# GELU of the first half of each row times second half

A Trainium2 kernel in Tile, and a series of changes to it. Each change is traced through the code, then its result is given.

The 16384 rows are cut into 16 tiles of 128 partitions by R = 8 rows, and two input buffers x_bufs and two output buffers o_bufs alternate by i % 2. For each step of rows nc.scalar writes the GELU of the first half into o_bufs[k], and nc.vector multiplies it in place by the second half. nc.sync issues the loads and the stores of the last two tiles, and nc.scalar issues the other stores. gelu_done orders each product after its activation, mul_done orders stores and reloads after the products, and ready[k] counts both the stores from o_bufs[k] and the loads into x_bufs[k] before a buffer is used again. The first tile is loaded in two halves on first, and the first and last tiles run in three steps so that their stores start early.

## The reference

~~~python
import numpy as np
from scipy.special import erf
def setup_inputs():
    batch, seq, dim = (32, 512, 2048)
    return {'x': np.random.randn(batch, seq, dim).astype(np.float32)}
def reference(x: np.ndarray) -> np.ndarray:
    half_dim = x.shape[-1] // 2
    x1, x2 = (x[..., :half_dim].copy(), x[..., half_dim:].copy())
    gelu_x1 = 0.5 * x1 * (1 + erf(x1 / np.sqrt(2)))
    return (gelu_x1 * x2).astype(np.float32)
import numpy as _np_drawn
_drawn = setup_inputs
def setup_inputs():
    _np_drawn.random.seed(182683824)
    return _drawn()
~~~

## The kernel

This version passes the check below.

~~~python
from contextlib import ExitStack
import concourse.bass as bass
import concourse.tile as tile
from concourse import bass_utils, mybir
from concourse._compat import with_exitstack
GELU = mybir.ActivationFunctionType.Gelu
@with_exitstack
def kernel_body(
    ctx: ExitStack,
    tc: tile.TileContext,
    x: bass.AP,
    out: bass.AP,
):
    nc = tc.nc
    P = nc.NUM_PARTITIONS
    x_flat = x.flatten_outer_dims()
    out_flat = out.flatten_outer_dims()
    n_rows, dim = x_flat.shape
    half = dim // 2
    R = 8
    x_t = x_flat.rearrange("(n p r) d -> n p r d", p=P, r=R)
    o_t = out_flat.rearrange("(n p r) d -> n p r d", p=P, r=R)
    n_tiles = x_t.shape[0]
    x_bufs = [nc.alloc_sbuf_tensor(f"x{k}_tile", [P, R, dim], x.dtype) for k in range(2)]
    o_bufs = [nc.alloc_sbuf_tensor(f"o{k}_tile", [P, R, half], out.dtype) for k in range(2)]
    first = [nc.alloc_semaphore(f"first{j}") for j in range(2)]
    ready = [nc.alloc_semaphore(f"ready{k}") for k in range(2)]
    gelu_done = nc.alloc_semaphore("gelu_done")
    mul_done = nc.alloc_semaphore("mul_done")
    tail_stored = nc.alloc_semaphore("tail_stored")
    n = {sem.name: 0 for sem in [*first, *ready, gelu_done, mul_done, tail_stored]}
    def counted(ins, sem, by):
        ins.then_inc(sem, by)
        n[sem.name] += by
    def load(i, rows, sem):
        ins = nc.sync.dma_start(out=x_bufs[i % 2][:, rows, :], in_=x_t[i][:, rows, :])
        counted(ins, sem, 16)
        return ins
    def store(queue, i, rows, sem):
        queue.wait_ge(mul_done, n[mul_done.name])
        counted(
            queue.dma_start(out=o_t[i][:, rows, :], in_=o_bufs[i % 2][:, rows, :]), sem, 16
        )
    for ins in (
        load(0, slice(0, 4), first[0]),
        load(0, slice(4, 8), first[1]),
        load(1, slice(0, 8), ready[1]),
    ):
        tc.no_tile_sem_insts.add(ins.ins.name)
    tc.close()
    tc.compile()
    for i in range(n_tiles):
        k = i % 2
        last = i == n_tiles - 1
        pieces = i == 0 or last
        steps = ((0, 2), (2, 4), (4, 8)) if pieces else ((0, 5), (5, 8))
        for lo, hi in steps:
            rows = slice(lo, hi)
            if i == 0 and lo % 4 == 0:
                nc.scalar.wait_ge(first[lo // 4], 16)
            elif lo == 0:
                nc.scalar.wait_ge(ready[k], n[ready[k].name])
            counted(
                nc.scalar.activation(
                    out=o_bufs[k][:, rows, :], in_=x_bufs[k][:, rows, :half], func=GELU
                ),
                gelu_done,
                1,
            )
            nc.vector.wait_ge(gelu_done, n[gelu_done.name])
            counted(
                nc.vector.tensor_mul(
                    out=o_bufs[k][:, rows, :],
                    in0=o_bufs[k][:, rows, :],
                    in1=x_bufs[k][:, rows, half:],
                ),
                mul_done,
                1,
            )
            if pieces and hi % 4 == 0:
                if last:
                    store(nc.sync, i, slice(hi - 4, hi), tail_stored)
                else:
                    store(nc.scalar, i, slice(hi - 4, hi), ready[k])
        if not pieces:
            if i == n_tiles - 2:
                store(nc.sync, i, slice(0, R), tail_stored)
            else:
                store(nc.scalar, i, slice(0, R), ready[k])
        if i + 2 < n_tiles:
            nc.sync.wait_ge(mul_done, n[mul_done.name])
            load(i + 2, slice(0, R), ready[k])
    nc.scalar.drain()
    for sem in (*first, *ready):
        nc.scalar.sem_clear(sem)
    nc.vector.drain()
    nc.vector.sem_clear(gelu_done)
    nc.sync.sem_clear(mul_done)
    nc.sync.wait_ge(tail_stored, n[tail_stored.name]).then_inc(
        tail_stored, -n[tail_stored.name]
    )
_INS = ['x']
_OUTS = [((32, 512, 1024), 'float32')]
def kernel(**inputs):
    import numpy as _np
    import concourse.bacc as _bacc
    import concourse.tile as _tile
    from concourse import mybir as _mybir
    from concourse.bass_utils import run_bass_kernel_spmd as _run
    nc = _bacc.Bacc("TRN2", target_bir_lowering=False, num_devices=1)
    arrays, args = {}, []
    for name in _INS:
        a = _np.ascontiguousarray(inputs[name])
        if a.dtype.kind in "iu":
            a = a.astype(_np.int64)
        arrays[f"in_{name}_dram"] = a
        args.append(nc.dram_tensor(f"in_{name}_dram", a.shape, _mybir.dt.from_np(a.dtype), kind="ExternalInput").ap())
    for i, (shape, dtype) in enumerate(_OUTS):
        dt = _mybir.dt.from_np(_np.dtype(dtype))
        args.append(nc.dram_tensor(f"out_{i}_dram", shape, dt, kind="ExternalOutput").ap())
    with _tile.TileContext(nc) as tc:
        kernel_body(tc, *args)
    r = _run(nc, [arrays], core_ids=[0])
    got = tuple(r.results[0][f"out_{i}_dram"] for i in range(len(_OUTS)))
    return got[0]
~~~

## The check

Each version is built for the chip and then run in the instruction-level simulator with its race detector on. The run must end, and the outputs must be finite and agree with the reference within bounds. A version can fail by a data race (a PSUM bank conflict among them), a semaphore race, a deadlock, NaN or inf, wrong values, a read of memory that it has not written, or a refusal by the build. The simulator fills memory that was never written with NaN and refuses most reads of bytes that still belong to an earlier tile. Tile gives a tile its slot at its first write; tiles of one tag take their slots in the order in which the code first writes them, while other ready work may be reordered; a deadlock over slots is found when the kernel is built.

## Change 1, to the kernel above

~~~diff
--- before.py
+++ after.py
@@ -62,7 +62,7 @@
                 nc.scalar.wait_ge(ready[k], n[ready[k].name])
             counted(
                 nc.scalar.activation(
-                    out=o_bufs[k][:, rows, :], in_=x_bufs[k][:, rows, :half], func=GELU
+                    out=x_bufs[k][:, rows, :half], in_=x_bufs[k][:, rows, :half], func=GELU
                 ),
                 gelu_done,
                 1,
~~~

The activation now writes its result in place over the first half of x_bufs[k], while tensor_mul still reads in0 from o_bufs[k]. Two things are to be checked: whether the rows of o_bufs[k] that tensor_mul reads as in0 have been written with GELU values, and whether the next load into x_bufs[k] is ordered after the activation's in-place write.

`nc.alloc_sbuf_tensor(f"o{k}_tile", ...)` reserves the output buffers and writes nothing into them. The activation was the line that filled `o_bufs[k][:, rows, :]` before the product; it now writes `x_bufs[k][:, rows, :half]`. The one remaining writer of o_bufs is tensor_mul itself, and its in0 reads the same rows that it is about to write.

At i = 0 the first step is rows 0 to 2 with k = 0. nc.scalar waits for first[0], the activation changes x_bufs[0] in place, gelu_done reaches 1, and nc.vector starts its first tensor_mul. Its in0 covers rows 0 and 1 of o0_tile, which no instruction has written, so the read meets memory that was never filled.

The second place is in order. The load into x_bufs[k] follows `nc.sync.wait_ge(mul_done, n[mul_done.name])`, each counted tensor_mul follows its gelu_done wait, and so the in-place writes are finished before the reload. The unwritten read comes at the very first product.

Verdict: it reads memory that it has not written, or goes out of bounds.

Result: the version read memory that it had not written, or went out of bounds.

~~~text
RuntimeError: Attempt to read data for sbuf tensor o0_tile (id: 8) accessed memory that's uninitialized
~~~

## Change 2, to the kernel above

~~~diff
--- before.py
+++ after.py
@@ -21,36 +21,41 @@
     x_t = x_flat.rearrange("(n p r) d -> n p r d", p=P, r=R)
     o_t = out_flat.rearrange("(n p r) d -> n p r d", p=P, r=R)
     n_tiles = x_t.shape[0]
-    x_bufs = [nc.alloc_sbuf_tensor(f"x{k}_tile", [P, R, dim], x.dtype) for k in range(2)]
-    o_bufs = [nc.alloc_sbuf_tensor(f"o{k}_tile", [P, R, half], out.dtype) for k in range(2)]
+    B = 3
+    x_bufs = [nc.alloc_sbuf_tensor(f"x{k}_tile", [P, R, dim], x.dtype) for k in range(B)]
+    o_bufs = [
+        x_bufs[k][:, : R // 2, :].rearrange("p r (h d) -> p (r h) d", h=2) for k in range(B)
+    ]
     first = [nc.alloc_semaphore(f"first{j}") for j in range(2)]
-    ready = [nc.alloc_semaphore(f"ready{k}") for k in range(2)]
+    ready = [nc.alloc_semaphore(f"ready{k}") for k in range(B)]
+    late = nc.alloc_semaphore("late")
     gelu_done = nc.alloc_semaphore("gelu_done")
     mul_done = nc.alloc_semaphore("mul_done")
     tail_stored = nc.alloc_semaphore("tail_stored")
-    n = {sem.name: 0 for sem in [*first, *ready, gelu_done, mul_done, tail_stored]}
+    n = {sem.name: 0 for sem in [*first, *ready, late, gelu_done, mul_done, tail_stored]}
     def counted(ins, sem, by):
         ins.then_inc(sem, by)
         n[sem.name] += by
     def load(i, rows, sem):
-        ins = nc.sync.dma_start(out=x_bufs[i % 2][:, rows, :], in_=x_t[i][:, rows, :])
+        ins = nc.sync.dma_start(out=x_bufs[i % B][:, rows, :], in_=x_t[i][:, rows, :])
         counted(ins, sem, 16)
         return ins
     def store(queue, i, rows, sem):
         queue.wait_ge(mul_done, n[mul_done.name])
         counted(
-            queue.dma_start(out=o_t[i][:, rows, :], in_=o_bufs[i % 2][:, rows, :]), sem, 16
+            queue.dma_start(out=o_t[i][:, rows, :], in_=o_bufs[i % B][:, rows, :]), sem, 16
         )
     for ins in (
         load(0, slice(0, 4), first[0]),
         load(0, slice(4, 8), first[1]),
         load(1, slice(0, 8), ready[1]),
+        load(2, slice(0, 8), ready[2]),
     ):
         tc.no_tile_sem_insts.add(ins.ins.name)
     tc.close()
     tc.compile()
     for i in range(n_tiles):
-        k = i % 2
+        k = i % B
         last = i == n_tiles - 1
         pieces = i == 0 or last
         steps = ((0, 2), (2, 4), (4, 8)) if pieces else ((0, 5), (5, 8))
@@ -60,9 +65,11 @@
                 nc.scalar.wait_ge(first[lo // 4], 16)
             elif lo == 0:
                 nc.scalar.wait_ge(ready[k], n[ready[k].name])
+            if i == B and lo == 5:
+                nc.scalar.wait_ge(late, 16)
             counted(
                 nc.scalar.activation(
-                    out=o_bufs[k][:, rows, :], in_=x_bufs[k][:, rows, :half], func=GELU
+                    out=x_bufs[k][:, rows, :half], in_=x_bufs[k][:, rows, :half], func=GELU
                 ),
                 gelu_done,
                 1,
@@ -71,7 +78,7 @@
             counted(
                 nc.vector.tensor_mul(
                     out=o_bufs[k][:, rows, :],
-                    in0=o_bufs[k][:, rows, :],
+                    in0=x_bufs[k][:, rows, :half],
                     in1=x_bufs[k][:, rows, half:],
                 ),
                 mul_done,
@@ -87,11 +94,14 @@
                 store(nc.sync, i, slice(0, R), tail_stored)
             else:
                 store(nc.scalar, i, slice(0, R), ready[k])
-        if i + 2 < n_tiles:
+        if i == 0:
             nc.sync.wait_ge(mul_done, n[mul_done.name])
-            load(i + 2, slice(0, R), ready[k])
+            load(B, slice(4, R), late)
+        if i + B < n_tiles:
+            nc.sync.wait_ge(ready[k], n[ready[k].name])
+            load(i + B, slice(0, 4 if i == 0 else R), ready[k])
     nc.scalar.drain()
-    for sem in (*first, *ready):
+    for sem in (*first, *ready, late):
         nc.scalar.sem_clear(sem)
     nc.vector.drain()
     nc.vector.sem_clear(gelu_done)
~~~

The change uses three input buffers, runs GELU in place, packs products into o_bufs views of x_bufs, and splits tile 3's load using late. Two things are to be checked: whether each tensor_mul's writes through o_bufs are ordered after the preceding tensor_mul's reads of those bytes, and whether every increment of ready has landed and been waited for before its sem_clear.

o_bufs[k] packs eight rows of 1024 into the first four rows of x_bufs[k], so o row j lies at elements 1024j to 1024j + 1023 of a partition. At tile 0 the first tensor_mul, rows 0 to 2, reads x rows 0 and 1, elements 0 to 4095. The second, rows 2 to 4, writes o rows 2 and 3, elements 2048 to 4095, which is x row 1 of x0_tile. Between the two, nc.vector waits only for gelu_done >= 2, which the second activation raises; that says nothing about the first tensor_mul. The Trainium skill, "VectorE: DVE Perf Modes", calls the drain between vector instructions a start-to-start gap and no data fence, so queue order supplies no synchronization. The write races with the earlier read.

ready holds a second fault. Tile 13's store adds 16 to ready[1], no tile 16 exists to wait for it, and `nc.scalar.drain()` does not wait for a DMA before `sem_clear`. That stands at the kernel's end; the race on x0_tile is met in tile 0.

Verdict: it fails with a data race.

Result: the version failed with a data race.

~~~text
RaceCondition: Single-core race (core 0)
WRITE(x0_tile) without proper synchronization with prior op READ(x0_tile) which is DVE instruction #1, but this WRITE is only synchronized with DVE instructions through #0.
Prior Instruction I-90 : DVE TensorTensor wait:S[gelu_done]>=1 out=[dt.float32@x0_tile_set:[[16384, 128], [1, 2048]]] in=[dt.float32@x0_tile_set:[[16384, 128], [2048, 2], [1, 1024]], dt.float32@x0_tile_set+1024:[[16384, 128], [2048, 2], [1, 1024]]] op=AluOpType.mult  update:S[mul_done]++1
Current Instruction I-93 : DVE TensorTensor wait:S[gelu_done]>=2 out=[dt.float32@x0_tile_set+2048:[[16384, 128], [1, 2048]]] in=[dt.float32@x0_tile_set+4096:[[16384, 128], [2048, 2], [1, 1024]], dt.float32@x0_tile_set+5120:[[16384, 128], [2048, 2], [1, 1024]]] op=AluOpType.mult  update:S[mul_done]++1
~~~

## Change 3, to the kernel above

~~~diff
--- before.py
+++ after.py
@@ -28,7 +28,11 @@
     gelu_done = nc.alloc_semaphore("gelu_done")
     mul_done = nc.alloc_semaphore("mul_done")
     tail_stored = nc.alloc_semaphore("tail_stored")
-    n = {sem.name: 0 for sem in [*first, *ready, gelu_done, mul_done, tail_stored]}
+    stored = [nc.alloc_semaphore(f"stored{k}") for k in range(2)]
+    n = {
+        sem.name: 0
+        for sem in [*first, *ready, *stored, gelu_done, mul_done, tail_stored]
+    }
     def counted(ins, sem, by):
         ins.then_inc(sem, by)
         n[sem.name] += by
@@ -60,6 +64,8 @@
                 nc.scalar.wait_ge(first[lo // 4], 16)
             elif lo == 0:
                 nc.scalar.wait_ge(ready[k], n[ready[k].name])
+            if lo == 0 and n[stored[k].name]:
+                nc.scalar.wait_ge(stored[k], n[stored[k].name])
             counted(
                 nc.scalar.activation(
                     out=o_bufs[k][:, rows, :], in_=x_bufs[k][:, rows, :half], func=GELU
@@ -86,12 +92,12 @@
             if i == n_tiles - 2:
                 store(nc.sync, i, slice(0, R), tail_stored)
             else:
-                store(nc.scalar, i, slice(0, R), ready[k])
+                store(nc.gpsimd, i, slice(0, R), stored[k])
         if i + 2 < n_tiles:
             nc.sync.wait_ge(mul_done, n[mul_done.name])
             load(i + 2, slice(0, R), ready[k])
     nc.scalar.drain()
-    for sem in (*first, *ready):
+    for sem in (*first, *ready, *stored):
         nc.scalar.sem_clear(sem)
     nc.vector.drain()
     nc.vector.sem_clear(gelu_done)
~~~

The whole-tile stores that nc.scalar issued on ready[k] move to nc.gpsimd on new semaphores stored[k], which nc.scalar waits on before a tile's first activation. Two things are to be checked: whether ready[k] and stored[k] together hold back the activation until o_bufs[k] has been stored, and whether stored and mul_done are cleared only after their last increments and waits.

`store(nc.gpsimd, i, slice(0, R), stored[k])` serves tiles 1 to 13, while tile 0's two half stores stay on ready[0]. Before tile 2 the count of stored[0] is 0 and no wait on it is emitted, but ready[0] is awaited at 48: two stores and the load of tile 2. From tile 3 on, new increments of ready[k] are loads, and the added wait names every store recorded on stored[k], including that of tile i - 2. Both waits stand on nc.scalar ahead of the activation that overwrites o_bufs[k].

stored[0] collects six stores, 96, and tile 14 waits for 96. stored[1] collects seven, 112, and tile 15 waits for 112. nc.scalar makes these waits itself and clears afterwards.

nc.gpsimd last waits on mul_done for tile 13's store. stored[1] reaches 112 only through that store; tile 15's activations, products and final nc.sync stores follow, and nc.sync clears mul_done after waiting for the last product.

Verdict: it passes the check.

Result: the version passed the check.

## Change 4, to the kernel above

~~~diff
--- before.py
+++ after.py
@@ -20,6 +20,8 @@
     R = 8
     x_t = x_flat.rearrange("(n p r) d -> n p r d", p=P, r=R)
     o_t = out_flat.rearrange("(n p r) d -> n p r d", p=P, r=R)
+    x_g = x_flat.rearrange("(n j g r) d -> n g j (r d)", j=4, g=P // 4, r=R)
+    o_g = out_flat.rearrange("(n j g r) d -> n g j (r d)", j=4, g=P // 4, r=R)
     n_tiles = x_t.shape[0]
     x_bufs = [nc.alloc_sbuf_tensor(f"x{k}_tile", [P, R, dim], x.dtype) for k in range(2)]
     o_bufs = [nc.alloc_sbuf_tensor(f"o{k}_tile", [P, R, half], out.dtype) for k in range(2)]
@@ -32,15 +34,26 @@
     def counted(ins, sem, by):
         ins.then_inc(sem, by)
         n[sem.name] += by
+    def flat(rows):
+        return rows.rearrange("p r d -> p (r d)")
     def load(i, rows, sem):
-        ins = nc.sync.dma_start(out=x_bufs[i % 2][:, rows, :], in_=x_t[i][:, rows, :])
+        dst = x_bufs[i % 2][:, rows, :]
+        if i == 0:
+            ins = nc.sync.dma_start(out=dst, in_=x_t[i][:, rows, :])
+        else:
+            src = x_g[i][:, :, rows.start * dim : rows.stop * dim]
+            ins = nc.sync.dma_start(out=flat(dst), in_=src)
         counted(ins, sem, 16)
         return ins
     def store(queue, i, rows, sem):
         queue.wait_ge(mul_done, n[mul_done.name])
-        counted(
-            queue.dma_start(out=o_t[i][:, rows, :], in_=o_bufs[i % 2][:, rows, :]), sem, 16
-        )
+        src = o_bufs[i % 2][:, rows, :]
+        if i == 0:
+            ins = queue.dma_start(out=o_t[i][:, rows, :], in_=src)
+        else:
+            dst = o_g[i][:, :, rows.start * half : rows.stop * half]
+            ins = queue.dma_start(out=dst, in_=flat(src))
+        counted(ins, sem, 16)
     for ins in (
         load(0, slice(0, 4), first[0]),
         load(0, slice(4, 8), first[1]),
~~~

Tiles after the first are loaded and stored through x_g and o_g, which assign DRAM rows to partitions in another order with flattened rows. Two things are to be checked: whether load and store apply the same row-to-partition mapping to each tile, and whether the three-dimensional DRAM patterns match the flattened SBUF patterns in element order and extent.

x_g and o_g use one pattern, `"(n j g r) d -> n g j (r d)"` with j = 4, g = 32 and r = 8. In both, tile i takes the same 1024 rows as before, and the pair (g, j) names the block of eight rows at position 32j + g. The SBUF side walks partitions 0 to 127, so block (g, j) goes to partition 4g + j. The load places a block there, the activation and tensor_mul work within a partition, and the store sends partition 4g + j back to block (g, j). Both helpers branch on `i == 0`, so tile 0 keeps x_t and o_t on both sides, and the early load of tile 1 uses x_g as its store uses o_g.

A full load has 32 * 4 * 16384 elements in DRAM and 128 * 16384 in SBUF; a full store has 8192 per partition on either side. Inside a block, (r d) is row-major, as `flat` makes the SBUF rows. Tile 15's half stores take columns 0 to 4096 and 4096 to 8192, matching rows 0 to 4 and 4 to 8. The semaphores and their counts are untouched.

Verdict: it passes the check.

Result: the version passed the check.

## Change 5, on top of change 3

~~~diff
--- before.py
+++ after.py
@@ -64,8 +64,6 @@
                 nc.scalar.wait_ge(first[lo // 4], 16)
             elif lo == 0:
                 nc.scalar.wait_ge(ready[k], n[ready[k].name])
-            if lo == 0 and n[stored[k].name]:
-                nc.scalar.wait_ge(stored[k], n[stored[k].name])
             counted(
                 nc.scalar.activation(
                     out=o_bufs[k][:, rows, :], in_=x_bufs[k][:, rows, :half], func=GELU
@@ -92,12 +90,12 @@
             if i == n_tiles - 2:
                 store(nc.sync, i, slice(0, R), tail_stored)
             else:
-                store(nc.gpsimd, i, slice(0, R), stored[k])
+                store(nc.scalar, i, slice(0, R), ready[k])
         if i + 2 < n_tiles:
             nc.sync.wait_ge(mul_done, n[mul_done.name])
             load(i + 2, slice(0, R), ready[k])
     nc.scalar.drain()
-    for sem in (*first, *ready, *stored):
+    for sem in (*first, *ready):
         nc.scalar.sem_clear(sem)
     nc.vector.drain()
     nc.vector.sem_clear(gelu_done)
~~~

The whole-tile stores return to nc.scalar on ready[k], and the waits on stored and its clears are removed while its allocation stays. Two things are to be checked: whether the wait on ready[k] covers both the store from o_bufs[k] and the load into x_bufs[k], and whether stored remains at zero throughout and needs no clear.

Tiles 1 to 13 store through `store(nc.scalar, i, slice(0, R), ready[k])`, and load(i + 2) adds to the same ready[k]. Tile 2 waits for ready[0] at 48: tile 0's two half stores and the load of tile 2. Tile 3 waits for ready[1] at 48: the load of tile 1, its store, and the load of tile 3. Each later tile raises the count by 32, one store and one load. The awaited value is the full sum recorded for that buffer, so it cannot be reached while either transfer is incomplete, and the activation then finds x_bufs[k] loaded and o_bufs[k] stored.

stored[0] and stored[1] are allocated and entered in n with 0. After this change no `store` call takes them as its semaphore, no wait names them, and the final loop no longer lists them. They stay at zero, so there is nothing to clear.

The last waits are ready[0] at tile 14 and ready[1] at tile 15, both 240, which is every increment; nc.scalar clears them only after that.

Verdict: it passes the check.

Result: the version passed the check.

## Change 6, to the kernel above

~~~diff
--- before.py
+++ after.py
@@ -21,36 +21,41 @@
     x_t = x_flat.rearrange("(n p r) d -> n p r d", p=P, r=R)
     o_t = out_flat.rearrange("(n p r) d -> n p r d", p=P, r=R)
     n_tiles = x_t.shape[0]
-    x_bufs = [nc.alloc_sbuf_tensor(f"x{k}_tile", [P, R, dim], x.dtype) for k in range(2)]
-    o_bufs = [nc.alloc_sbuf_tensor(f"o{k}_tile", [P, R, half], out.dtype) for k in range(2)]
+    B = 3
+    x_bufs = [nc.alloc_sbuf_tensor(f"x{k}_tile", [P, R, dim], x.dtype) for k in range(B)]
+    o_bufs = [
+        x_bufs[k][:, : R // 2, :].rearrange("p r (h d) -> p (r h) d", h=2) for k in range(B)
+    ]
     first = [nc.alloc_semaphore(f"first{j}") for j in range(2)]
-    ready = [nc.alloc_semaphore(f"ready{k}") for k in range(2)]
+    ready = [nc.alloc_semaphore(f"ready{k}") for k in range(B)]
+    late = nc.alloc_semaphore("late")
     gelu_done = nc.alloc_semaphore("gelu_done")
     mul_done = nc.alloc_semaphore("mul_done")
     tail_stored = nc.alloc_semaphore("tail_stored")
-    n = {sem.name: 0 for sem in [*first, *ready, gelu_done, mul_done, tail_stored]}
+    n = {sem.name: 0 for sem in [*first, *ready, late, gelu_done, mul_done, tail_stored]}
     def counted(ins, sem, by):
         ins.then_inc(sem, by)
         n[sem.name] += by
     def load(i, rows, sem):
-        ins = nc.sync.dma_start(out=x_bufs[i % 2][:, rows, :], in_=x_t[i][:, rows, :])
+        ins = nc.sync.dma_start(out=x_bufs[i % B][:, rows, :], in_=x_t[i][:, rows, :])
         counted(ins, sem, 16)
         return ins
     def store(queue, i, rows, sem):
         queue.wait_ge(mul_done, n[mul_done.name])
         counted(
-            queue.dma_start(out=o_t[i][:, rows, :], in_=o_bufs[i % 2][:, rows, :]), sem, 16
+            queue.dma_start(out=o_t[i][:, rows, :], in_=o_bufs[i % B][:, rows, :]), sem, 16
         )
     for ins in (
         load(0, slice(0, 4), first[0]),
         load(0, slice(4, 8), first[1]),
         load(1, slice(0, 8), ready[1]),
+        load(2, slice(0, 8), ready[2]),
     ):
         tc.no_tile_sem_insts.add(ins.ins.name)
     tc.close()
     tc.compile()
     for i in range(n_tiles):
-        k = i % 2
+        k = i % B
         last = i == n_tiles - 1
         pieces = i == 0 or last
         steps = ((0, 2), (2, 4), (4, 8)) if pieces else ((0, 5), (5, 8))
@@ -60,18 +65,22 @@
                 nc.scalar.wait_ge(first[lo // 4], 16)
             elif lo == 0:
                 nc.scalar.wait_ge(ready[k], n[ready[k].name])
+            if i == B and lo == 5:
+                nc.scalar.wait_ge(late, 16)
             counted(
                 nc.scalar.activation(
-                    out=o_bufs[k][:, rows, :], in_=x_bufs[k][:, rows, :half], func=GELU
+                    out=x_bufs[k][:, rows, :half], in_=x_bufs[k][:, rows, :half], func=GELU
                 ),
                 gelu_done,
                 1,
             )
+            if lo:
+                nc.vector.wait_ge(mul_done, n[mul_done.name])
             nc.vector.wait_ge(gelu_done, n[gelu_done.name])
             counted(
                 nc.vector.tensor_mul(
                     out=o_bufs[k][:, rows, :],
-                    in0=o_bufs[k][:, rows, :],
+                    in0=x_bufs[k][:, rows, :half],
                     in1=x_bufs[k][:, rows, half:],
                 ),
                 mul_done,
@@ -87,11 +96,16 @@
                 store(nc.sync, i, slice(0, R), tail_stored)
             else:
                 store(nc.scalar, i, slice(0, R), ready[k])
-        if i + 2 < n_tiles:
+        if i == 0:
             nc.sync.wait_ge(mul_done, n[mul_done.name])
-            load(i + 2, slice(0, R), ready[k])
+            load(B, slice(4, R), late)
+        if i + B < n_tiles:
+            nc.sync.wait_ge(ready[k], n[ready[k].name])
+            load(i + B, slice(0, 4 if i == 0 else R), ready[k])
     nc.scalar.drain()
-    for sem in (*first, *ready):
+    for sem in ready:
+        nc.scalar.wait_ge(sem, n[sem.name])
+    for sem in (*first, *ready, late):
         nc.scalar.sem_clear(sem)
     nc.vector.drain()
     nc.vector.sem_clear(gelu_done)
~~~

The change uses three input buffers with in-place GELU and packed o_bufs views, splits tile 3's load with late, and adds waits on mul_done and ready. Two things are to be checked: whether all rows the (0, 5) activation of tile 3 reads have landed, and whether each tensor_mul's writes through o_bufs spare x_bufs values still to be read.

Tile 3's load comes in two parts on nc.sync: rows 4 to 8 on late, then rows 0 to 4 on ready[0]. Its (0, 5) activation waits for ready[0] at 48, made of tile 0's two stores and the second part, yet it also reads row 4 from the first part. Both parts span 128 partitions, so both use all 16 DMA engines in the same order. The Trainium skill, "DMA: Bandwidth & Descriptors", says an engine's semaphore increment lands only after all its earlier writes, across its queues. Sixteen increments from the second part therefore imply that the first has landed. Rows 5 to 8 are also covered by late.

A product up to row hi writes packed elements below 1024 * hi, while later steps read from 2048 * hi upward. What it overwrites was read by itself earlier in the stream, or by a preceding tensor_mul, and `nc.vector.wait_ge(mul_done, n[mul_done.name])` orders that one.

Reloads of stored rows wait for ready[k], and ready is awaited in full before its clear.

Verdict: it passes the check.

Result: the version passed the check.

## Change 7, on top of change 6

~~~diff
--- before.py
+++ after.py
@@ -28,11 +28,10 @@
     ]
     first = [nc.alloc_semaphore(f"first{j}") for j in range(2)]
     ready = [nc.alloc_semaphore(f"ready{k}") for k in range(B)]
-    late = nc.alloc_semaphore("late")
     gelu_done = nc.alloc_semaphore("gelu_done")
     mul_done = nc.alloc_semaphore("mul_done")
     tail_stored = nc.alloc_semaphore("tail_stored")
-    n = {sem.name: 0 for sem in [*first, *ready, late, gelu_done, mul_done, tail_stored]}
+    n = {sem.name: 0 for sem in [*first, *ready, gelu_done, mul_done, tail_stored]}
     def counted(ins, sem, by):
         ins.then_inc(sem, by)
         n[sem.name] += by
@@ -57,16 +56,13 @@
     for i in range(n_tiles):
         k = i % B
         last = i == n_tiles - 1
-        pieces = i == 0 or last
-        steps = ((0, 2), (2, 4), (4, 8)) if pieces else ((0, 5), (5, 8))
+        steps = ((0, 2), (2, 4), (4, 8)) if i == 0 or last else ((0, 5), (5, 8))
         for lo, hi in steps:
             rows = slice(lo, hi)
             if i == 0 and lo % 4 == 0:
                 nc.scalar.wait_ge(first[lo // 4], 16)
             elif lo == 0:
                 nc.scalar.wait_ge(ready[k], n[ready[k].name])
-            if i == B and lo == 5:
-                nc.scalar.wait_ge(late, 16)
             counted(
                 nc.scalar.activation(
                     out=x_bufs[k][:, rows, :half], in_=x_bufs[k][:, rows, :half], func=GELU
@@ -86,26 +82,20 @@
                 mul_done,
                 1,
             )
-            if pieces and hi % 4 == 0:
-                if last:
-                    store(nc.sync, i, slice(hi - 4, hi), tail_stored)
-                else:
-                    store(nc.scalar, i, slice(hi - 4, hi), ready[k])
-        if not pieces:
+            if last and hi % 4 == 0:
+                store(nc.sync, i, slice(hi - 4, hi), tail_stored)
+        if not last:
             if i == n_tiles - 2:
                 store(nc.sync, i, slice(0, R), tail_stored)
             else:
                 store(nc.scalar, i, slice(0, R), ready[k])
-        if i == 0:
-            nc.sync.wait_ge(mul_done, n[mul_done.name])
-            load(B, slice(4, R), late)
         if i + B < n_tiles:
             nc.sync.wait_ge(ready[k], n[ready[k].name])
-            load(i + B, slice(0, 4 if i == 0 else R), ready[k])
+            load(i + B, slice(0, R), ready[k])
     nc.scalar.drain()
     for sem in ready:
         nc.scalar.wait_ge(sem, n[sem.name])
-    for sem in (*first, *ready, late):
+    for sem in (*first, *ready):
         nc.scalar.sem_clear(sem)
     nc.vector.drain()
     nc.vector.sem_clear(gelu_done)
~~~

The semaphore late and tile 3's split load are removed, and tile 0 is now stored whole after its three steps. Two things are to be checked: whether load(i + B) writes x_bufs[k] only after the store from the aliased o_bufs[k] has finished, and whether the count waited on in ready[k] covers all eight rows that the activations then read.

At i = 0 the whole store reads o_bufs[0], which is x rows 0 to 4, after waiting for mul_done at 3, so all three products are finished. It raises ready[0] to 16. nc.sync then waits for ready[0] at 16 before `load(i + B, slice(0, R), ready[k])` writes x_bufs[0]. Rows 4 to 8 lie outside the stored view, but their last readers are the products that the store itself waited for. For i = 1 the awaited count is 32, load and store of tile 1; every later reload likewise waits for the store just recorded.

The reload is now one transfer of all eight rows. For tile 3 it raises ready[0] to 32, and the first activation waits for 32, so rows 0 to 5 and 5 to 8 have both landed. Tile 4 waits for 48 on ready[1], and tile 2's early load gives its 16 on ready[2].

No wait or clear of late remains. Tile 13's store brings ready[1] to 160, which the final loop awaits before clearing.

Verdict: it passes the check.

Result: the version passed the check.

## Change 8, on top of change 6

~~~diff
--- before.py
+++ after.py
@@ -55,7 +55,7 @@
     tc.close()
     tc.compile()
     for i in range(n_tiles):
-        k = i % B
+        k = i % 2
         last = i == n_tiles - 1
         pieces = i == 0 or last
         steps = ((0, 2), (2, 4), (4, 8)) if pieces else ((0, 5), (5, 8))
@@ -65,7 +65,7 @@
                 nc.scalar.wait_ge(first[lo // 4], 16)
             elif lo == 0:
                 nc.scalar.wait_ge(ready[k], n[ready[k].name])
-            if i == B and lo == 5:
+            if i == B and lo == 0:
                 nc.scalar.wait_ge(late, 16)
             counted(
                 nc.scalar.activation(
~~~

The loop index k becomes i % 2 while load and store still use i % B, and the wait on late moves to the step with lo == 0. Two things are to be checked: whether the activation and tensor_mul work on the buffers that load fills and store reads for tile i, and whether each wait on ready[k] covers the transfers of the buffer then used.

load and store pick their buffer by `i % B`, while the activation, the product and ready[k] now follow `i % 2`. At tile 2, k is 0: the activation works on x_bufs[0], which holds tile 3's rows, and the store sends o_bufs[2], which nothing has processed. The first place is therefore already wrong in value.

The counts show an earlier failure. Tile 1 leaves ready[1] at 48: load 1, store 1 and load 4. Tile 3 has k = 1, so it waits for ready[1] at 48; the moved wait on late passes too. Its store reads o_bufs[0], a view of x0_tile, and raises ready[1] to 64. Tile 4 has k = 0 and waits for ready[0] at 80, built from tile 0's stores, the first rows of load 3, store 2 and load 5. Its activation then writes rows 0 to 5 of x_bufs[0].

nc.scalar has waited for ready[1] only up to 48, so tile 3's store may still be reading x0_tile. This race occurs during the run, before any output is compared.

Verdict: it fails with a data race.

Result: the version failed with a data race.

~~~text
RaceCondition: Single-core race (core 0)
WRITE(x0_tile) without proper synchronization with prior op READ(x0_tile) that updates ready1 to 64, but this WRITE only waited on ready1 >= 48. The prior op is SDMA packets on HWDGE queue of Activation (qActDynamicHW) engines 0,1,2,3,4,5,6,7,8,9,10,11,12,13,14,15 (#4 on engine 0).
Prior Instruction I-142 : ACT DMACopy wait:S[mul_done]>=9 out=[dt.float32@out_0_dram_set+3145728:[[8192, 128], [1, 8192]]] in=[dt.float32@x0_tile_set:[[16384, 128], [1, 8192]]] queue=qActDynamicHW mode=Copy oob_is_err=True cce_op=AluOpType.bypass single_packet=False ant_dge_precooked=True  update:S[ready1]+=16
[cut]
~~~

## Change 9, on top of change 7

~~~diff
--- before.py
+++ after.py
@@ -65,7 +65,7 @@
                 nc.scalar.wait_ge(ready[k], n[ready[k].name])
             counted(
                 nc.scalar.activation(
-                    out=x_bufs[k][:, rows, :half], in_=x_bufs[k][:, rows, :half], func=GELU
+                    out=o_bufs[k][:, rows, :], in_=x_bufs[k][:, rows, :half], func=GELU
                 ),
                 gelu_done,
                 1,
~~~

The activation now writes its result to o_bufs[k], the packed view of x_bufs[k], while tensor_mul still reads in0 from the first half of x_bufs[k]. Two things are to be checked: whether in0 of tensor_mul holds the GELU of the matching rows, and whether the activation's writes through o_bufs[k] leave intact the x_bufs[k] values that later instructions read.

o_bufs[k] row j occupies elements 1024j to 1024j + 1023 of x_bufs[k]. At tile 0 the first activation reads the first halves of x rows 0 and 1, elements 0 to 1023 and 2048 to 3071, and writes o rows 0 and 1, elements 0 to 2047. tensor_mul's in0 for row 1 is elements 2048 to 3071, where this activation put nothing. Row 0's multiplier, elements 1024 to 2047, has been replaced by the GELU of row 1. The values are therefore wrong.

The second activation, rows 2 to 4, writes o rows 2 and 3, elements 2048 to 4095. That covers elements 2048 to 3071 of x0_tile, which the first activation reads. At lo = 2 neither branch emits a wait, so nothing stands between the two on nc.scalar. The Trainium skill, "ScalarE: Activation LUTs", reports that back-to-back activations overlap, so the second may begin before the first has finished.

This unordered write is met at the second step of tile 0, ahead of any comparison of the wrong products.

Verdict: it fails with a data race.

Result: the version failed with a data race.

~~~text
RaceCondition: Single-core race (core 0)
WRITE(x0_tile) without proper synchronization with prior op READ(x0_tile) which is Activation instruction #1, but this WRITE is only synchronized with Activation instructions through #0.
Prior Instruction I-88 : ACT Activation wait:S[first0]>=16 out=[dt.float32@x0_tile_set:[[16384, 128], [1, 2048]]] in=[dt.float32@x0_tile_set:[[16384, 128], [2048, 2], [1, 1024]], 0, 1, 0] func=ActivationFunctionType.Gelu  update:S[gelu_done]++1
Current Instruction I-91 : ACT Activation out=[dt.float32@x0_tile_set+2048:[[16384, 128], [1, 2048]]] in=[dt.float32@x0_tile_set+4096:[[16384, 128], [2048, 2], [1, 1024]], 0, 1, 0] func=ActivationFunctionType.Gelu  update:S[gelu_done]++1
~~~

## Change 10, on top of change 3

~~~diff
--- before.py
+++ after.py
@@ -87,7 +87,7 @@
                 if last:
                     store(nc.sync, i, slice(hi - 4, hi), tail_stored)
                 else:
-                    store(nc.scalar, i, slice(hi - 4, hi), ready[k])
+                    store(nc.gpsimd, i, slice(hi - 4, hi), stored[k])
         if not pieces:
             if i == n_tiles - 2:
                 store(nc.sync, i, slice(0, R), tail_stored)
~~~

Tile 0's two half-tile stores move from nc.scalar on ready[k] to nc.gpsimd on stored[k]. Two things are to be checked: whether the wait on stored[0] before tile 2's first activation covers both half-tile stores from o_bufs[0], and whether the counts waited on in ready[0] match the loads that still increment it.

Tile 0's half stores now each add 16 to stored[0], so its recorded count is 32 when the loop reaches tile 2. The condition `lo == 0 and n[stored[k].name]` then holds, and nc.scalar waits for stored[0] at 32, the sum of both transfers, before the activation overwrites o_bufs[0]. Tile 4 waits for 48, and so on up to 128 at tile 14. stored[1] runs as in the version it starts from, up to 112 at tile 15.

ready[0] keeps only loads. The load of tile 2 raises it to 16, and tile 2 waits for 16; each further even tile adds one load and 16 to the awaited count, ending at 112 for tile 14. Tile 0 itself waits on first, so no wait on ready[0] asks for the stores that moved away.

Every increment of stored and ready has been awaited by nc.scalar when it clears them. nc.gpsimd's waits on mul_done precede its stores, whose completion nc.scalar awaits before the last products, which nc.sync waits for before it clears mul_done.

Verdict: it passes the check.

Result: the version passed the check.

## Change 11, on top of change 10

~~~diff
--- before.py
+++ after.py
@@ -97,10 +97,13 @@
             nc.sync.wait_ge(mul_done, n[mul_done.name])
             load(i + 2, slice(0, R), ready[k])
     nc.scalar.drain()
-    for sem in (*first, *ready, *stored):
+    for sem in (*first, *ready):
         nc.scalar.sem_clear(sem)
     nc.vector.drain()
     nc.vector.sem_clear(gelu_done)
+    for sem in stored:
+        nc.gpsimd.wait_ge(sem, n[sem.name])
+        nc.gpsimd.sem_clear(sem)
     nc.sync.sem_clear(mul_done)
     nc.sync.wait_ge(tail_stored, n[tail_stored.name]).then_inc(
         tail_stored, -n[tail_stored.name]
~~~

The clears of stored move from nc.scalar to nc.gpsimd, which first waits for each semaphore to reach its final count. Two things are to be checked: whether the last waits of nc.scalar on stored[k] have passed before nc.gpsimd clears it, and whether the counts that nc.gpsimd waits for cover every increment of stored.

The stores on stored[0] total 128, the last being tile 12's, and nc.scalar waits for 128 before tile 14's first activation. nc.gpsimd issues its last store for tile 13 once mul_done covers tile 13's products, then waits for stored[0] at 128 and clears it. Those products need tile 13's activations and nothing that nc.scalar does for tile 14. No wait on nc.gpsimd follows nc.scalar's wait on stored[0].

So this order is open: tile 12's store brings stored[0] to 128, nc.gpsimd sees 128 and sets it to 0, and nc.scalar, still held by ready[0] for the load of tile 14, arrives afterwards and finds 0. No later store raises stored[0], so its wait would never be met. Whether it passes depends on timing. stored[1] has the same gap against tile 15's wait for 112, but is cleared second.

The other place is sound: 128 and 112 cover every increment, so no increment lands after a clear. The clear is ordered after the increments but not after nc.scalar's waits.

Verdict: it fails with a semaphore race.

Result: the version failed with a semaphore race.

~~~text
SemaphoreRace: Activation (I-260) waits for semaphore $107 stored0 >= 128 but is not ordered after Pool (I-291) (cleared it to 0), which can make it false again after Pool (I-243) (incremented it to 128) met it: on hardware the wait may pass before that, after it, or never.
~~~
